# A change to a kernel

A Trainium2 kernel in raw Bass. Each change is traced through the code before it is run; then its result is given, and at the end why.

## The inputs

From the reference program:

~~~python
D_MODEL = 1024
BATCH = 1
SEQ = 512
DEPTH = 1
HEAD_DIM = 64
HEADS_PER_GROUP = 4
DILATED_GROUPS = ((128, 1), (512, 4), (2048, 16))
N_GROUPS = len(DILATED_GROUPS)
N_ATTN_HEADS = N_GROUPS * HEADS_PER_GROUP
ATTN_WIDTH = N_ATTN_HEADS * HEAD_DIM
ATTN_OUT_WIDTH = HEADS_PER_GROUP * HEAD_DIM
ROT_DIM = HEAD_DIM // 4
ROPE_THETA = 500000.0
BLOCK = 128
POOL_WINDOWS = (2, 4, 8, 16)
POOL_GROUP_WIDTH = 128
POOL_WIDTH = len(POOL_WINDOWS) * POOL_GROUP_WIDTH
N_BRANCHES = 2
IN_WIDTH = 3 * ATTN_WIDTH + POOL_WIDTH + N_BRANCHES * D_MODEL
D_FF = 2816
RMS_EPS = 1e-6
DEPTH_2 = 2
N_A_LAYERS = DEPTH_2 // 2
N_B_LAYERS = DEPTH_2 - N_A_LAYERS
RET_HEADS = 4
RET_QK_DIM = 256
RET_V_DIM = 512
RET_WIDTH = RET_HEADS * RET_V_DIM
RET_QK_WIDTH = RET_HEADS * RET_QK_DIM
RET_CHUNK = 128
ROPE_BASE = 10000.0
SB_HEADS = 8
SB_QK_DIM = 128
SB_V_DIM = 256
SB_QK_WIDTH = SB_HEADS * SB_QK_DIM
SB_WIDTH = SB_HEADS * SB_V_DIM
SB_BLOCK = 128
EPS = 1e-6
_drawn_inputs = setup_inputs
def setup_inputs(seed=0):
    out = dict(first_inputs(seed))
    for name, value in second_inputs(seed + 1).items():
        if name != "x":
            out[name + "_2"] = value
    return out
def setup_inputs(seed=0):
    import zlib
    import numpy as np
    out = dict(_drawn_inputs(seed))
    spreads = {}
    factors = {'ffn1_norm': 3.145,
     'mix_norm': 2.907,
     'pool_scale': 3.282,
     'ffn2_norm': 4.103,
     'ret_norm_post_2': 3.319,
     'kv_norm_2': 4.507,
     'sb_norm_pre_2': 4.259,
     'sb_norm_post_2': 4.973}
    for name, (base, spread) in spreads.items():
        noise = np.random.default_rng([zlib.crc32(name.encode()), seed]).standard_normal(out[name].shape)
        drawn = base * np.exp(spread * noise) if base else spread * noise
        out[name] = __import__('jax').numpy.asarray(drawn.astype(out[name].dtype))
    for name, factor in factors.items():
        out[name] = (out[name] * factor).astype(out[name].dtype)
    return out
~~~

## The kernel

This version passes the check below. Parts that the changes do not touch are left out, as marked.

~~~python
from contextlib import ExitStack, contextmanager
import numpy as np
import concourse.bass as bass
from concourse import mybir
F32 = mybir.dt.float32
F32R = mybir.dt.float32r
ALU = mybir.AluOpType
ACT = mybir.ActivationFunctionType
AX_X = mybir.AxisListType.X
P = 128
TOK = 512
D = 1024
DC = D // P
FF = 2816
FC = FF // P
BLK = P * P // P
SLAB = 16 * BLK
RING = 2
BANKS = 4
EPS = 1e-6
NEG = -1e30
N_GROUPS, GROUP_HEADS, HEAD = 3, 4, 64
DIL = 4
UNITS = 2 * DIL
KEYS = TOK + 2 * P
POOL_WINDOWS = (2, 4, 8, 16)
PAD = max(POOL_WINDOWS)
RET_HEADS, RET_KC, RET_VC = 4, 2, 4
SB_HEADS, SB_VC = 8, 2
TB = TOK // P
TRI = [TOK - P * m for m in range(TB)]
TRI_AT = [sum(TRI[:m]) for m in range(TB)]
TRI_COLS = sum(TRI)
RET_SKIP = -(TB + RET_VC + 2) % BANKS
RET_BANKS = TB + RET_VC + 2 + RET_SKIP
GAINS = ["ffn1_norm", "mix_norm", "ffn2_norm", "final_norm", "ret_norm_pre_2", "ret_norm_post_2",
# ... lines 37 to 40 left out
    def at(self, extra=0):
        return self.k + extra if self.turn is None else self.turn * self.per + (self.k + extra)
    def landed(self):
        first = 16 * (self.k // RING + 1)
        return first if self.turn is None else self.turn * (16 * self.per // RING) + first
    def next(self, by=1):
        self.k += by
        return self.at()
@contextmanager
def loop(eng, times, *steps):
    with eng.Fori(0, times) as i:
        begin = [c.k for c, _ in steps]
        for c, per in steps:
            c.turn, c.per = i, per
        yield i
        for (c, per), k in zip(steps, begin):
            assert c.k == k + per, (c.k - k, per)
            c.turn, c.k = None, k + per * times
def block_kernel(nc, dram, out):
    with ExitStack() as ctx:
        def sb(name, shape, dt=F32, scope=ctx):
            return scope.enter_context(nc.sbuf_tensor(name, shape, dt))
        def sem(name):
            return ctx.enter_context(nc.semaphore(name))
# ... lines 65 to 68 left out
        x_hi = sb("x_hi", [P, DC, TOK], F32R)
        x_lo = sb("x_lo", [P, DC, TOK], F32R)
        tmp = sb("tmp", [P, 6 * TOK])
        ssq = sb("ssq", [P, TOK])
        rstd = sb("rstd", [P, TOK])
        gains = sb("gains", [P, len(GAINS), DC])
        pool_scale = sb("pool_scale", [P, len(POOL_WINDOWS)])
        ident = sb("ident", [P, P])
        mean_d = sb("mean_d", [P, P])
        mean_v = sb("mean_v", [P, P])
        diag_neg = sb("diag_neg", [P, P])
        signs = sb("signs", [P, 3, P])
        rot_r = sb("rot_r", [P, P], F32R)
        tri_r = sb("tri_r", [P, P], F32R)
        ones_r = sb("ones_r", [P, P], F32R)
        eps = sb("eps", [P, 1])
        o_tok = rstd[:].rearrange("p (k d) -> p k d", d=HEAD)
        def t(i, width=TOK):
            return tmp[:, i * TOK:i * TOK + width]
        with ExitStack() as scope:
            g_hi = sb("g_hi", [P, FC, TOK], F32R, scope)
            g_lo = sb("g_lo", [P, FC, TOK], F32R, scope)
        with ExitStack() as scope:
            o_hi = sb("o_hi", [P, 2, TOK], F32R, scope)
            o_lo = sb("o_lo", [P, 2, TOK], F32R, scope)
            pool_hi = sb("pool_hi", [P, 4, TOK], F32R, scope)
# ... lines 95 to 113 left out
            y_ret = sb("y_ret", [P, DC, TOK], F32, scope)
# ... lines 115 to 125 left out
            y_sb = sb("y_sb", [P, DC, TOK], F32, scope)
            kv_hi = sb("kv_hi", [P, DC, TOK], F32R, scope)
            kv_lo = sb("kv_lo", [P, DC, TOK], F32R, scope)
            skq_hi = sb("skq_hi", [P, 2, TOK], F32R, scope)
            skq_lo = sb("skq_lo", [P, 2, TOK], F32R, scope)
            sv_hi = sb("sv_hi", [P, TB, 256], F32R, scope)
            sv_lo = sb("sv_lo", [P, TB, 256], F32R, scope)
# ... lines 133 to 137 left out
        acc = ctx.enter_context(nc.psum_tensor("acc", [P, BANKS, TOK], F32))
        att = ctx.enter_context(nc.psum_tensor("att", [P, BANKS, TOK], F32))
        raw_landed = [sem(f"raw_landed{i}") for i in range(RING)]
        const_landed = sem("const_landed")
        x_landed = sem("x_landed")
        mix_landed = sem("mix_landed")
        ret_landed = sem("ret_landed")
        out_landed = sem("out_landed")
# ... lines 146 to 148 left out
        seg_done = sem("seg_done")
        acc_free = sem("acc_free")
        att_full = sem("att_full")
        att_free = sem("att_free")
        fn_ready = sem("fn_ready")
# ... lines 154 to 157 left out
        val_ready = sem("val_ready")
        hi_ready = sem("hi_ready")
        op_ready = sem("op_ready")
        ssq_ready = sem("ssq_ready")
        dve_step = sem("dve_step")
        h_ready = sem("h_ready")
        block = ctx.enter_context(nc.Block())
        @block.sync
        def _(sp):
            n = Count()
            def fetch(src, cols=SLAB):
                sp.wait_ge(w_ready, n.at(1))
                slot = n.k % RING
                sp.dma_start(raw[:, slot, 0:cols], src).then_inc(raw_landed[slot], 16)
                n.next()
            def ffn(name):
                with loop(sp, FC // 2, (n, 2)) as i:
                    for j in range(2):
                        fetch(dram[name + "_up"][2 * i + j])
                with loop(sp, DC, (n, 2)) as i:
                    for j in range(2):
                        fetch(dram[name + "_down"][2 * i + j], FC // 2 * BLK)
            for c in range(DC):
                sp.dma_start(h[:, c, :], dram["x"][:, c, :]).then_inc(x_landed, 16)
            ffn("ffn1")
            for g in range(N_GROUPS):
                fetch(dram["mix_qk"][0, g])
# ... lines 185 to 210 left out
                fetch(dram["ret_head"][RET_HEADS - 1, j])
            for j in range(2):
                fetch(dram["ret_out"][RET_HEADS - 1, j])
            fetch(dram["sb_kq"][0])
            fetch(dram["sb_v"][0])
            fetch(dram["sb_g"][0])
            fetch(dram["sb_kq"][1])
            fetch(dram["sb_v"][1])
# ... lines 219 to 231 left out
        FFN_SEGS = FC * 2 + DC * 2
        MIX_SEGS = 3 * 2 + 3 * 2 + 2 * 2 + 4 + 3 * 2 + DC * 4 + DC
        @block.gpsimd
        def _(pool):
            for dst, name in ((gains, "gains"), (pool_scale, "pool_scale"), (ident, "ident"), (mean_d, "mean_d"),
                              (mean_v, "mean_v"), (diag_neg, "diag_neg"), (signs, "signs")):
                pool.dma_start(dst[:], dram[name]).then_inc(const_landed, 16)
            pool.wait_ge(seg_done, FFN_SEGS)
            for dst, name in ((rope_a, "rope_a"), (band, "band"), (classes, "classes"), (rcount, "rcount")):
                pool.dma_start(dst[:], dram[name]).then_inc(mix_landed, 16)
            pool.wait_ge(seg_done, 2 * FFN_SEGS + MIX_SEGS)
            for dst, name in ((rope_b, "rope_b"), (decay, "decay")):
                pool.dma_start(dst[:], dram[name]).then_inc(ret_landed, 16)
        @block.scalar
        def _(act):
            n, s, u, b = Count(), Count(), Count(), Count()
            val, turn = Count(), Count()
            def prep():
                slot = n.k % RING
                act.wait_ge(raw_landed[slot], n.landed())
                if s.k:
                    act.wait_ge(seg_done, s.at())
                nc.scalar.activation(w_hi[:, slot, :], raw[:, slot, :], ACT.Copy).then_inc(w_hi_ready, 1)
                n.next()
            def split_val(dst, src):
                act.wait_ge(val_ready, val.next())
                nc.scalar.activation(dst, src, ACT.Copy).then_inc(hi_ready, 1)
            def split_acc(dst, src, seg):
                act.wait_ge(seg_done, s.at(seg))
                nc.scalar.activation(dst, src, ACT.Copy).then_inc(hi_ready, 1)
            def std_of(skip=0):
                bank = b.k % BANKS
                act.wait_ge(att_full, b.next(1 + skip))
                nc.scalar.activation(t(5), att[:, bank, :], ACT.Sqrt, bias=eps[:]).then_inc(fn_ready, 1)
            def norm(dst):
                std_of()
                for c in range(DC):
                    split_val(dst[:, c, :], t(c % 4))
            def ffn():
                norm(x_hi)
                with loop(act, FC // 2, (n, 2), (s, 4), (u, 4)) as i:
                    for j in range(2):
                        prep()
                        act.wait_ge(seg_done, s.at(1))
                        nc.scalar.activation(t(j), acc[:, u.k % BANKS, :], ACT.Silu).then_inc(fn_ready, 1)
                        act.wait_ge(acc_free, u.at(BANKS + 2))
                        nc.scalar.activation(g_hi[:, 2 * i + j, :], t(2 + j), ACT.Copy).then_inc(hi_ready, 1)
                        s.next(2)
                        u.next(2)
                with loop(act, DC // 4, (n, 8), (s, 8), (u, 4)):
                    for j in range(8):
                        prep()
                        s.next()
                    u.next(4)
            act.wait_ge(const_ready, 1)
            prep()
            ffn()
            norm(x_hi)
            def rope_split(o):
                split_acc(stage_hi[:, o * TOK:(o + 1) * TOK], acc[:, u.k % BANKS, :], 1)
                s.next()
                u.next()
# ... lines 294 to 368 left out
                    s.next(2)
                u.next(4)
            ffn()
            std_of()
            norm(x_hi)
            def rope_split_b(o):
                for c in range(RET_KC):
                    split_val(rqk_hi[:, o, c, :], t(2 * c))
# ... lines 377 to 394 left out
            def ret_body(last):
                ret_v(0)
                for m in range(TB):
                    act.wait_ge(att_free, b.next() + BANKS)
                    nc.scalar.activation(rs_hi[:, TRI_AT[m]:TRI_AT[m] + TRI[m]], t(m, TRI[m]),
                                         ACT.Copy).then_inc(hi_ready, 1)
                ret_v(1)
                gate(r_gate[:, 0:2, :])
                b.next(RET_VC)
                gate(r_gate[:, 2:4, :])
                b.next()
                if not last:
                    prep()
                    s.next(2)
                std_of(RET_SKIP)
                if not last:
                    prep()
                    s.next(2)
                    u.next(4)
                for c in range(RET_VC):
                    split_val(rv_hi[:, c, :], r_out[:, c, :])
                if not last:
                    for o in range(2):
                        rope_split_b(o)
                for j in range(2):
                    prep()
                    s.next(4)
                    u.next(4)
# ... lines 423 to 425 left out
                ret_body(False)
            ret_body(True)
            std_of()
            std_of()
            for c in range(DC):
                split_val(x_hi[:, c, :], t(2 * (c % 2)))
                split_val(kv_hi[:, c, :], t(2 * (c % 2) + 1))
            def sb_kq():
                prep()
                for o in range(2):
                    split_acc(skq_hi[:, o, :], acc[:, u.k % BANKS, :], 1)
                    s.next()
                    u.next()
            def sb_v():
                prep()
                for o in range(2):
                    split_acc(sv_hi[:, 2 * o:2 * o + 2, :],
                              acc[:, u.k % BANKS, :].rearrange("p (k c) -> p k c", k=2), 1)
                    s.next()
                    u.next()
# ... lines 446 to 462 left out
            def sb_body(first, last):
                prep()
                sb_soft()
                s.next(2)
                if not first:
                    prep()
                for o in range(2):
                    act.wait_ge(acc_free, u.next() + BANKS)
                    nc.scalar.activation(s_gate[:, o, :], s_gate[:, o, :], ACT.Silu).then_inc(fn_ready, 1)
                if not first:
                    s.next(DC)
                    u.next(DC)
                sb_weights()
                if not last:
                    sb_kq()
                sb_gated()
                if not last:
                    sb_v()
            act_step, step = sem("act_step"), Count()
            sb_kq()
            sb_v()
            sb_body(True, False)
            with loop(act, SB_HEADS // 2 - 1, (n, 8), (s, 28), (u, 28), (b, 2 * (2 * TB + SB_VC)),
                      (val, 4), (step, 4)):
                for j in range(2):
                    sb_body(False, False)
            sb_body(False, True)
            std_of()
        @block.vector
        def _(dve):
            n, s, u, b = Count(), Count(), Count(), Count()
            fn, hi, step, sq, prob, mix, op = (Count() for _ in range(7))
            tt = nc.vector.tensor_tensor
            stt = nc.vector.scalar_tensor_tensor
            def prep():
                slot = n.k % RING
                dve.wait_ge(w_hi_ready, n.at(1))
                tt(w_lo[:, slot, :], raw[:, slot, :], w_hi[:, slot, :].bitcast(F32), ALU.subtract).then_inc(w_ready, 1)
                n.next()
            def link(ins):
                ins.then_inc(dve_step, 1)
                dve.wait_ge(dve_step, step.next())
            def low(dst, src, hi_part, done=op_ready):
                dve.wait_ge(hi_ready, hi.next())
                tt(dst, src, hi_part.bitcast(F32), ALU.subtract).then_inc(done, 1)
                if done is op_ready:
                    op.next()
            def settle():
                dve.wait_ge(op_ready, op.at())
            def add_square(src, first):
                if first:
                    tt(ssq[:], src, src, ALU.mult).then_inc(ssq_ready, 1)
                else:
                    dve.wait_ge(ssq_ready, sq.at())
                    link(tt(t(4), src, src, ALU.mult))
                    tt(ssq[:], ssq[:], t(4), ALU.add).then_inc(ssq_ready, 1)
                sq.next()
            def rstd_of(skip=0):
                dve.wait_ge(fn_ready, fn.next())
                nc.vector.reciprocal(rstd[:], t(5)).then_inc(att_free, 1 + skip)
                dve.wait_ge(att_free, b.next(1 + skip) + BANKS)
            def norm(gain, dst_hi, dst_lo):
                rstd_of()
                for c in range(DC + 1):
                    if c < DC:
                        stt(t(c % 4), h[:, c, :], gains[:, gain, c:c + 1], rstd[:], ALU.mult, ALU.mult).then_inc(val_ready, 1)
                    if c:
                        low(dst_lo[:, c - 1, :], t((c - 1) % 4), dst_hi[:, c - 1, :])
            def ffn(gain):
                norm(gain, x_hi, x_lo)
                with loop(dve, FC // 2, (n, 2), (s, 4), (u, 4), (fn, 2), (hi, 2), (op, 2)) as i:
                    for j in range(2):
                        prep()
                        dve.wait_ge(fn_ready, fn.next())
                        dve.wait_ge(seg_done, s.next(2))
                        tt(t(2 + j), t(j), acc[:, (u.k + 1) % BANKS, :], ALU.mult).then_inc(acc_free, 2)
                        u.next(2)
                        low(g_lo[:, 2 * i + j, :], t(2 + j), g_hi[:, 2 * i + j, :])
                nc.vector.memset(ssq[:], 0.0).then_inc(ssq_ready, 1)
                sq.next()
                with loop(dve, DC // 4, (n, 8), (s, 8), (u, 4), (step, 4), (sq, 4)) as i:
                    for j in range(4):
                        prep()
                        prep()
                        dve.wait_ge(seg_done, s.next(2))
                        stt(h[:, 4 * i + j, :], acc[:, u.k % BANKS, :], 0.5, h[:, 4 * i + j, :],
                            ALU.mult, ALU.add).then_inc(acc_free, 1)
                        dve.wait_ge(acc_free, u.next() + BANKS)
                        add_square(h[:, 4 * i + j, :], False)
            nc.vector.memset(eps[:], EPS).then_inc(w_ready, RING)
            dve.wait_ge(const_landed, 7 * 16)
            nc.vector.tensor_copy(rot_r[:], signs[:, 0, :]).then_inc(acc_free, BANKS)
            nc.vector.tensor_copy(tri_r[:], signs[:, 1, :]).then_inc(att_free, BANKS)
            nc.vector.tensor_copy(ones_r[:], signs[:, 2, :]).then_inc(const_ready, 1)
            dve.wait_ge(const_ready, 1)
            dve.wait_ge(x_landed, 16 * DC)
            for c in range(DC):
                add_square(h[:, c, :], c == 0)
            prep()
            ffn(0)
            norm(1, x_hi, x_lo)
            dve.wait_ge(mix_landed, 4 * 16)
            def rope_split(o):
                cols = slice(o * TOK, (o + 1) * TOK)
                settle()
                low(stage_lo[:, cols], acc[:, u.k % BANKS, :], stage_hi[:, cols])
                tt(t(o), acc[:, u.k % BANKS, :], rope_a[:, 0, :], ALU.mult).then_inc(acc_free, 1)
                s.next()
                u.next()
# ... lines 572 to 690 left out
            with loop(dve, DC // 4, (n, 2), (s, 4), (u, 4), (step, 4), (sq, 4)) as i:
                for j in range(2):
                    prep()
                    for o in range(2):
                        c = 4 * i + (2 * j + o)
                        dve.wait_ge(seg_done, s.next())
                        tt(h[:, c, :], acc[:, u.k % BANKS, :], h[:, c, :], ALU.add).then_inc(acc_free, 1)
                        dve.wait_ge(acc_free, u.next() + BANKS)
                        add_square(h[:, c, :], False)
            ffn(2)
            rstd_of()
            for c in range(DC):
                link(stt(h[:, c, :], h[:, c, :], gains[:, 3, c:c + 1], rstd[:], ALU.mult, ALU.mult))
                add_square(h[:, c, :], c == 0)
            norm(4, x_hi, x_lo)
            dve.wait_ge(ret_landed, 2 * 16)
            def rope_products(o):
                dve.wait_ge(seg_done, s.next(2))
                settle()
                x1, x2 = acc[:, u.k % BANKS, :], acc[:, (u.k + 1) % BANKS, :]
# ... lines 711 to 740 left out
            def ret_body(head, last):
# ... lines 742 to 789 left out
                for j in range(2):
                    prep()
                    for o in range(4):
                        c = 4 * j + o
                        dve.wait_ge(seg_done, s.next())
                        tt(y_ret[:, c, :], acc[:, u.k % BANKS, :], y_ret[:, c, :], ALU.add).then_inc(acc_free, 1)
                        u.next()
            link(nc.vector.memset(y_ret[:], 0.0))
            for o in range(2):
                ret_rope(o)
            with loop(dve, RET_HEADS - 1, (n, 8), (s, 20), (u, 20), (b, RET_BANKS), (fn, RET_VC + 1),
                      (hi, 4 + TB + RET_VC + 2 * RET_KC), (step, 2 + 3 + 1), (sq, RET_VC),
                      (op, TB + 1 + RET_VC + 2 * RET_KC)) as head:
                ret_body(head, False)
            ret_body(RET_HEADS - 1, True)
            def post_norm(y, gain, final):
                dve.wait_ge(acc_free, u.at(BANKS))
                for c in range(DC):
                    add_square(y[:, c, :], c == 0)
                rstd_of()
                for c in range(DC):
                    link(stt(t(c % 4), y[:, c, :], gains[:, gain, c:c + 1], rstd[:], ALU.mult, ALU.mult))
                    if final:
                        tt(h[:, c, :], h[:, c, :], t(c % 4), ALU.add).then_inc(h_ready, 1)
                    else:
                        link(tt(h[:, c, :], h[:, c, :], t(c % 4), ALU.add))
                        add_square(h[:, c, :], c == 0)
            post_norm(y_ret, 5, False)
            rstd_of()
            for c in range(DC + 1):
                if c < DC:
                    settle()
                    for k, gain in enumerate((7, 6)):
                        stt(t(2 * (c % 2) + k), h[:, c, :], gains[:, gain, c:c + 1], rstd[:], ALU.mult,
                            ALU.mult).then_inc(val_ready, 1)
                if c:
                    low(x_lo[:, c - 1, :], t(2 * ((c - 1) % 2)), x_hi[:, c - 1, :])
                    low(kv_lo[:, c - 1, :], t(2 * ((c - 1) % 2) + 1), kv_hi[:, c - 1, :])
            link(nc.vector.memset(y_sb[:], 0.0))
            def sb_kq():
                prep()
                for o in range(2):
                    low(skq_lo[:, o, :], acc[:, u.k % BANKS, :], skq_hi[:, o, :], acc_free)
                    s.next()
                    u.next()
            def sb_v():
                prep()
                for o in range(2):
                    low(sv_lo[:, 2 * o:2 * o + 2, :], acc[:, u.k % BANKS, :].rearrange("p (k c) -> p k c", k=2),
                        sv_hi[:, 2 * o:2 * o + 2, :], acc_free)
                    s.next()
                    u.next()
            def sb_out(first, last):
                for c in range(first, last):
                    dve.wait_ge(seg_done, s.next())
                    tt(y_sb[:, c, :], acc[:, u.k % BANKS, :], y_sb[:, c, :], ALU.add).then_inc(acc_free, 1)
                    u.next()
            SCALE = float(P) ** -0.5
# ... lines 848 to 888 left out
                if not last:
                    sb_v()
            sb_kq()
            sb_v()
            sb_body(True, False)
            with loop(dve, SB_HEADS // 2 - 1, (n, 8), (s, 28), (u, 28), (b, 2 * (2 * TB + SB_VC)),
                      (fn, 2 * (1 + SB_VC)), (hi, 2 * (2 + SB_VC + 4)), (op, 2 * (2 + SB_VC))):
                for j in range(2):
                    sb_body(False, False)
            sb_body(False, True)
            sb_out(0, DC)
            post_norm(y_sb, 8, True)
        @block.tensor
        def _(pe):
            n, u, b = Count(), Count(), Count()
# ... lines 904 to 906 left out
            def slab():
                pe.wait_ge(w_ready, n.at(RING + 1))
                slot = n.k % RING
                n.next()
                return lambda i, width=BLK: (w_hi[:, slot, i * width:(i + 1) * width],
                                             w_lo[:, slot, i * width:(i + 1) * width])
# ... lines 913 to 916 left out
            def side_bank():
                pe.wait_ge(att_free, b.at(1))
                b.next()
                return att[:, (b.k - 1) % BANKS, :]
            def passes(dst, still, move, first, last):
                mm(dst, still[0], move[0], start=first, stop=False)
                mm(dst, still[0], move[1], start=False, stop=False)
                return mm(dst, still[1], move[0], start=False, stop=last)
            def project(w, first_block, x, chunks=DC, wait=None):
                dst = bank()
                for c in range(chunks):
                    if wait is not None:
                        pe.wait_ge(op_ready, op.at(wait - op.k + c + 1))
                    last = passes(dst, w(first_block + c), (x[0][:, c, :], x[1][:, c, :]), c == 0, c == chunks - 1)
                last.then_inc(seg_done, 1)
            def values(x, blocks):
                w = slab()
                for k in range(TB):
                    if k % 2 == 0:
                        dst = bank()
                    for c in range(DC):
                        last = passes(dst[:, 256 * (k % 2):256 * (k % 2) + 256],
                                      (x[0][:, c, blocks[k]], x[1][:, c, blocks[k]]), w(c, 256), c == 0, c == DC - 1)
                    if k % 2:
                        last.then_inc(seg_done, 1)
            def mean_square(skip=0, mean=mean_d):
                pe.wait_ge(ssq_ready, sq.at())
                dst = side_bank()
                b.next(skip)
                mm(dst, mean[:], ssq[:], start=True, stop=True).then_inc(att_full, 1 + skip)
            x = (x_hi, x_lo)
            def pair(wait=None):
                w = slab()
                dst = bank(), bank()
                for c in range(DC):
                    if wait is not None:
                        pe.wait_ge(op_ready, wait + c + 1)
                    for o in range(2):
                        last = passes(dst[o], w(o * DC + c), (x[0][:, c, :], x[1][:, c, :]), c == 0, c == DC - 1)
                        if c == DC - 1:
                            last.then_inc(seg_done, 1)
            def ffn(adds):
                sq.next(adds)
                mean_square()
                at = op.k
                op.next(DC)
                with loop(pe, FC // 2, (n, 2), (u, 4), (op, 2)):
                    for j in range(2):
                        pair(at if j == 0 else None)
                    op.next(2)
                with loop(pe, DC // 4, (n, 8), (u, 4)):
                    for j in range(4):
                        dst = bank()
                        for half in range(2):
                            w = slab()
                            k0 = half * FC // 2
                            if j == 0:
                                pe.wait_ge(op_ready, op.at(k0 + FC // 2 - FC))
                            for k in range(FC // 2):
                                last = passes(dst, w(k), (g_hi[:, k0 + k, :], g_lo[:, k0 + k, :]),
                                              k0 + k == 0, k0 + k == FC - 1)
                            last.then_inc(seg_done, 1)
# ... lines 979 to 1087 left out
            with loop(pe, DC // 4, (n, 2), (u, 4)):
                for j in range(2):
                    w = slab()
                    project(w, 0, (m_hi, m_lo), wait=at if j == 0 else None)
                    project(w, DC, (m_hi, m_lo))
            ffn(1 + DC)
            sq.next(1 + DC)
            mean_square()
            sq.next(DC)
            mean_square()
            op.next(DC)
            pe.wait_ge(op_ready, op.at())
            def ret_body(last):
                values(x, plain)
                pe.wait_ge(op_ready, op.at())
                for m in range(TB):
                    dst = side_bank()
                    for c in range(RET_KC):
                        ins = passes(dst[:, 0:TRI[m]], (rqk_hi[:, 1, c, plain[m]], rqk_lo[:, 1, c, plain[m]]),
                                     (rqk_hi[:, 0, c, P * m:], rqk_lo[:, 0, c, P * m:]), c == 0, c == RET_KC - 1)
                    ins.then_inc(att_full, 1)
                values(x, plain)
                pair()
                op.next(TB)
                pe.wait_ge(op_ready, op.at())
                pe.wait_ge(acc_free, u.at(BANKS - 2))
                for c in range(RET_VC):
                    dst = side_bank()
                    for m in range(TB):
                        cols = slice(TRI_AT[m], TRI_AT[m] + TRI[m])
                        ins = passes(dst[:, P * m:], (rv_hi[:, m, P * c:P * c + P], rv_lo[:, m, P * c:P * c + P]),
                                     (rs_hi[:, cols], rs_lo[:, cols]), m == 0, m == TB - 1)
                    ins.then_inc(att_full, 1)
                pair()
                pe.wait_ge(op_ready, op.next())
                mm(side_bank(), mean_v[:], t(4), start=True, stop=True).then_inc(att_full, 1)
                if not last:
                    pair()
                sq.next(RET_VC)
                mean_square(RET_SKIP, mean_v)
                if not last:
                    pair()
                normed = op.k
                op.next(RET_VC)
                if not last:
                    op.next(2 * RET_KC)
                for j in range(2):
                    w = slab()
                    for o in range(4):
                        project(w, 4 * o, (rv_hi, rv_lo), 4, wait=normed if j + o == 0 else None)
            for o in range(2):
                pair()
                op.next(RET_KC)
            pe.wait_ge(op_ready, op.at())
            with loop(pe, RET_HEADS - 1, (n, 8), (u, 20), (b, RET_BANKS), (op, TB + 1 + RET_VC + 2 * RET_KC),
                      (sq, RET_VC)):
                ret_body(False)
            ret_body(True)
            for c in range(2):
                sq.next(DC)
                mean_square()
            op.next(2 * DC)
            pe.wait_ge(op_ready, op.at())
            kv = (kv_hi, kv_lo)
            def sb_kq():
                w = slab()
                project(w, 0, kv)
                project(w, DC, x)
            def sb_out():
                pe.wait_ge(op_ready, op.at())
                w = slab()
                for c in range(DC):
                    project(w, SB_VC * c, (so_hi, so_lo), SB_VC)
            def sb_body(first, last):
                pe.wait_ge(acc_free, u.at(BANKS - 2))
                for m in range(TB):
                    passes(side_bank()[:, 0:TRI[m]], (skq_hi[:, 0, plain[m]], skq_lo[:, 0, plain[m]]),
                           (skq_hi[:, 1, P * m:], skq_lo[:, 1, P * m:]), True, True).then_inc(att_full, 1)
                pair()
                if not first:
                    sb_out()
                pe.wait_ge(op_ready, op.next())
                for m in range(TB):
                    dst = side_bank()
                    for k in range(m, TB):
                        cols = slice(TRI_AT[k], TRI_AT[k] + TRI[k])
                        still = tri_r if k == m else ones_r
                        mm(dst[:, P * (k - m):TRI[m]], still[:], sp_hi[:, cols], start=k == m, stop=False)
                        ins = mm(dst[:, P * (k - m):TRI[m]], still[:], sp_lo[:, cols], start=False, stop=k == TB - 1)
                    ins.then_inc(att_full, 1)
                if not last:
                    sb_kq()
                pe.wait_ge(op_ready, op.next())
                pe.wait_ge(acc_free, u.at(BANKS - 2 - (0 if first else DC) - (0 if last else 2)))
                for d in range(SB_VC):
                    dst = side_bank()
                    for m in range(TB):
                        cols = slice(TRI_AT[m], TRI_AT[m] + TRI[m])
                        ins = passes(dst[:, P * m:], (sv_hi[:, m, P * d:P * d + P], sv_lo[:, m, P * d:P * d + P]),
                                     (sp_hi[:, cols], sp_lo[:, cols]), m == 0, m == TB - 1)
                    ins.then_inc(att_full, 1)
                if not last:
                    values(kv, plain)
                op.next(SB_VC)
            sb_kq()
            values(kv, plain)
            sb_body(True, False)
            with loop(pe, SB_HEADS // 2 - 1, (n, 8), (u, 28), (b, 2 * (2 * TB + SB_VC)), (op, 2 * (2 + SB_VC))):
                for j in range(2):
# ... lines 1197 to 1241 left out
    kv, sbi, sbo = a["w_kv_2"], a["sb_w_in_2"][0], tiles(a["sb_w_out_2"][0])
# ... lines 1243 to 1277 left out
    first = np.arange(1, PAD + 1, dtype=f)
# ... lines 1279 to 1287 left out
def kernel(**inputs):
# ... lines 1289 to 1293 left out
    arrays, dram = {}, {}
    for name, a in laid.items():
        a = np.ascontiguousarray(a)
        arrays[f"in_{name}"] = a
        dram[name] = nc.dram_tensor(f"in_{name}", a.shape, mybir.dt.from_np(a.dtype), kind="ExternalInput").ap()
    out = nc.dram_tensor("result", (P, DC, TOK), F32, kind="ExternalOutput").ap()
# ... lines 1300 to 1303 left out
~~~

## The check

Each version is built for the chip and then run in the instruction-level simulator with its race detector on. The run must end, and the outputs must be finite and agree with the reference within bounds. A version can fail by a data race, a semaphore race, a deadlock, NaN or inf, wrong values, a read of memory that it has not written, or a refusal by the build. The simulator fills memory that was never written with NaN and refuses most reads of bytes that still belong to an earlier tile.

## Change 1, to the kernel above

~~~diff
--- before.py
+++ after.py
@@ -77,17 +77,22 @@
         mean_d = sb("mean_d", [P, P])
         mean_v = sb("mean_v", [P, P])
         diag_neg = sb("diag_neg", [P, P])
-        signs = sb("signs", [P, 3, P])
         rot_r = sb("rot_r", [P, P], F32R)
         tri_r = sb("tri_r", [P, P], F32R)
         ones_r = sb("ones_r", [P, P], F32R)
         eps = sb("eps", [P, 1])
+        signs = tmp[:, 4 * TOK:4 * TOK + 3 * P].rearrange("p (k c) -> p k c", k=3)
         o_tok = rstd[:].rearrange("p (k d) -> p k d", d=HEAD)
         def t(i, width=TOK):
             return tmp[:, i * TOK:i * TOK + width]
         with ExitStack() as scope:
             g_hi = sb("g_hi", [P, FC, TOK], F32R, scope)
             g_lo = sb("g_lo", [P, FC, TOK], F32R, scope)
+            gsq = sb("gsq", [P, TOK], F32, scope)
+            mean_eps = sb("mean_eps", [P, P], F32, scope)
+            gain_sq = sb("gain_sq", [P, DC], F32, scope)
+            gain_ret = sb("gain_ret", [P, DC], F32, scope)
+            eps_sq = sb("eps_sq", [P, 1], F32, scope)
         with ExitStack() as scope:
             o_hi = sb("o_hi", [P, 2, TOK], F32R, scope)
             o_lo = sb("o_lo", [P, 2, TOK], F32R, scope)
@@ -139,7 +144,7 @@
         att = ctx.enter_context(nc.psum_tensor("att", [P, BANKS, TOK], F32))
         raw_landed = [sem(f"raw_landed{i}") for i in range(RING)]
         const_landed = sem("const_landed")
-        x_landed = sem("x_landed")
+        x_landed = [sem(f"x_landed{c}") for c in range(DC)]
         mix_landed = sem("mix_landed")
         ret_landed = sem("ret_landed")
         out_landed = sem("out_landed")
@@ -158,6 +163,7 @@
         val_ready = sem("val_ready")
         hi_ready = sem("hi_ready")
         op_ready = sem("op_ready")
+        sq_ready = sem("sq_ready")
         ssq_ready = sem("ssq_ready")
         dve_step = sem("dve_step")
         h_ready = sem("h_ready")
@@ -178,7 +184,7 @@
                     for j in range(2):
                         fetch(dram[name + "_down"][2 * i + j], FC // 2 * BLK)
             for c in range(DC):
-                sp.dma_start(h[:, c, :], dram["x"][:, c, :]).then_inc(x_landed, 16)
+                sp.dma_start(h[:, c, :], dram["x"][:, c, :]).then_inc(x_landed[c], 16)
             ffn("ffn1")
             for g in range(N_GROUPS):
                 fetch(dram["mix_qk"][0, g])
@@ -211,8 +217,8 @@
                 fetch(dram["ret_head"][RET_HEADS - 1, j])
             for j in range(2):
                 fetch(dram["ret_out"][RET_HEADS - 1, j])
+            fetch(dram["sb_v"][0])
             fetch(dram["sb_kq"][0])
-            fetch(dram["sb_v"][0])
             fetch(dram["sb_g"][0])
             fetch(dram["sb_kq"][1])
             fetch(dram["sb_v"][1])
@@ -235,7 +241,7 @@
         def _(pool):
             for dst, name in ((gains, "gains"), (pool_scale, "pool_scale"), (ident, "ident"), (mean_d, "mean_d"),
                               (mean_v, "mean_v"), (diag_neg, "diag_neg"), (signs, "signs")):
-                pool.dma_start(dst[:], dram[name]).then_inc(const_landed, 16)
+                pool.dma_start(dst if name == "signs" else dst[:], dram[name]).then_inc(const_landed, 16)
             pool.wait_ge(seg_done, FFN_SEGS)
             for dst, name in ((rope_a, "rope_a"), (band, "band"), (classes, "classes"), (rcount, "rcount")):
                 pool.dma_start(dst[:], dram[name]).then_inc(mix_landed, 16)
@@ -259,10 +265,14 @@
             def split_acc(dst, src, seg):
                 act.wait_ge(seg_done, s.at(seg))
                 nc.scalar.activation(dst, src, ACT.Copy).then_inc(hi_ready, 1)
-            def std_of(skip=0):
+            def std_of(skip=0, bias=eps):
                 bank = b.k % BANKS
                 act.wait_ge(att_full, b.next(1 + skip))
-                nc.scalar.activation(t(5), att[:, bank, :], ACT.Sqrt, bias=eps[:]).then_inc(fn_ready, 1)
+                nc.scalar.activation(t(5), att[:, bank, :], ACT.Sqrt, bias=bias[:]).then_inc(fn_ready, 1)
+            def square(c, src):
+                if c >= 4:
+                    act.wait_ge(ssq_ready, sq.at(c - 3))
+                nc.scalar.activation(t(c % 4), src, ACT.Square).then_inc(sq_ready, 1)
             def norm(dst):
                 std_of()
                 for c in range(DC):
@@ -283,8 +293,13 @@
                         prep()
                         s.next()
                     u.next(4)
+            sq = Count()
+            for c in range(DC):
+                act.wait_ge(x_landed[c], 16)
+                square(c, h[:, c, :])
+            sq.next(DC + 2 * (1 + DC) + 1 + DC + RET_HEADS * RET_VC + DC)
+            prep()
             act.wait_ge(const_ready, 1)
-            prep()
             ffn()
             norm(x_hi)
             def rope_split(o):
@@ -369,8 +384,10 @@
                     s.next(2)
                 u.next(4)
             ffn()
+            std_of(bias=eps_sq)
+            for c in range(DC):
+                split_val(x_hi[:, c, :], t(c % 4))
             std_of()
-            norm(x_hi)
             def rope_split_b(o):
                 for c in range(RET_KC):
                     split_val(rqk_hi[:, o, c, :], t(2 * c))
@@ -426,10 +443,19 @@
                 ret_body(False)
             ret_body(True)
             std_of()
-            std_of()
             for c in range(DC):
-                split_val(x_hi[:, c, :], t(2 * (c % 2)))
-                split_val(kv_hi[:, c, :], t(2 * (c % 2) + 1))
+                act.wait_ge(val_ready, val.next())
+                nc.scalar.activation(y_ret[:, c, :], h[:, c, :], ACT.Square).then_inc(sq_ready, 1)
+            norm(kv_hi)
+            prep()
+            for c in range(2):
+                split_val(x_hi[:, c, :], t(c % 4))
+            for k in range(TB):
+                split_acc(sv_hi[:, k, :], acc[:, u.k % BANKS, 0:256], 1)
+                s.next()
+                u.next()
+            for c in range(2, DC):
+                split_val(x_hi[:, c, :], t(c % 4))
             def sb_kq():
                 prep()
                 for o in range(2):
@@ -480,18 +506,20 @@
                     sb_v()
             act_step, step = sem("act_step"), Count()
             sb_kq()
-            sb_v()
             sb_body(True, False)
             with loop(act, SB_HEADS // 2 - 1, (n, 8), (s, 28), (u, 28), (b, 2 * (2 * TB + SB_VC)),
                       (val, 4), (step, 4)):
                 for j in range(2):
                     sb_body(False, False)
             sb_body(False, True)
+            for c in range(DC):
+                act.wait_ge(acc_free, u.next() + BANKS)
+                square(c, y_sb[:, c, :])
             std_of()
         @block.vector
         def _(dve):
             n, s, u, b = Count(), Count(), Count(), Count()
-            fn, hi, step, sq, prob, mix, op = (Count() for _ in range(7))
+            fn, hi, step, sq, prob, mix, op, squared = (Count() for _ in range(8))
             tt = nc.vector.tensor_tensor
             stt = nc.vector.scalar_tensor_tensor
             def prep():
@@ -509,27 +537,38 @@
                     op.next()
             def settle():
                 dve.wait_ge(op_ready, op.at())
-            def add_square(src, first):
+            def add_square(src, first, weight=None):
                 if first:
                     tt(ssq[:], src, src, ALU.mult).then_inc(ssq_ready, 1)
                 else:
                     dve.wait_ge(ssq_ready, sq.at())
                     link(tt(t(4), src, src, ALU.mult))
+                    if weight is not None:
+                        stt(gsq[:], t(4), weight, gsq[:], ALU.mult, ALU.add)
                     tt(ssq[:], ssq[:], t(4), ALU.add).then_inc(ssq_ready, 1)
+                sq.next()
+            def sum_square(c):
+                dve.wait_ge(sq_ready, squared.next())
+                if c == 0:
+                    nc.vector.tensor_copy(ssq[:], t(0)).then_inc(ssq_ready, 1)
+                else:
+                    dve.wait_ge(ssq_ready, sq.at())
+                    tt(ssq[:], ssq[:], t(c % 4), ALU.add).then_inc(ssq_ready, 1)
                 sq.next()
             def rstd_of(skip=0):
                 dve.wait_ge(fn_ready, fn.next())
                 nc.vector.reciprocal(rstd[:], t(5)).then_inc(att_free, 1 + skip)
                 dve.wait_ge(att_free, b.next(1 + skip) + BANKS)
-            def norm(gain, dst_hi, dst_lo):
+            def norm_chunks(gain, dst_hi, dst_lo, first=0, last=DC):
+                settle()
+                for c in range(first, last + 1):
+                    if c < last:
+                        stt(t(c % 4), h[:, c, :], gain[:, c:c + 1], rstd[:], ALU.mult, ALU.mult).then_inc(val_ready, 1)
+                    if c > first:
+                        low(dst_lo[:, c - 1, :], t((c - 1) % 4), dst_hi[:, c - 1, :])
+            def ffn(gain, final=False):
                 rstd_of()
-                for c in range(DC + 1):
-                    if c < DC:
-                        stt(t(c % 4), h[:, c, :], gains[:, gain, c:c + 1], rstd[:], ALU.mult, ALU.mult).then_inc(val_ready, 1)
-                    if c:
-                        low(dst_lo[:, c - 1, :], t((c - 1) % 4), dst_hi[:, c - 1, :])
-            def ffn(gain):
-                norm(gain, x_hi, x_lo)
+                norm_chunks(gains[:, gain, :], x_hi, x_lo)
                 with loop(dve, FC // 2, (n, 2), (s, 4), (u, 4), (fn, 2), (hi, 2), (op, 2)) as i:
                     for j in range(2):
                         prep()
@@ -538,6 +577,8 @@
                         tt(t(2 + j), t(j), acc[:, (u.k + 1) % BANKS, :], ALU.mult).then_inc(acc_free, 2)
                         u.next(2)
                         low(g_lo[:, 2 * i + j, :], t(2 + j), g_hi[:, 2 * i + j, :])
+                if final:
+                    link(nc.vector.memset(gsq[:], 0.0))
                 nc.vector.memset(ssq[:], 0.0).then_inc(ssq_ready, 1)
                 sq.next()
                 with loop(dve, DC // 4, (n, 8), (s, 8), (u, 4), (step, 4), (sq, 4)) as i:
@@ -548,19 +589,19 @@
                         stt(h[:, 4 * i + j, :], acc[:, u.k % BANKS, :], 0.5, h[:, 4 * i + j, :],
                             ALU.mult, ALU.add).then_inc(acc_free, 1)
                         dve.wait_ge(acc_free, u.next() + BANKS)
-                        add_square(h[:, 4 * i + j, :], False)
+                        add_square(h[:, 4 * i + j, :], False, gain_sq[:, bass.ds(4 * i + j, 1)] if final else None)
             nc.vector.memset(eps[:], EPS).then_inc(w_ready, RING)
+            for c in range(DC):
+                sum_square(c)
             dve.wait_ge(const_landed, 7 * 16)
             nc.vector.tensor_copy(rot_r[:], signs[:, 0, :]).then_inc(acc_free, BANKS)
             nc.vector.tensor_copy(tri_r[:], signs[:, 1, :]).then_inc(att_free, BANKS)
             nc.vector.tensor_copy(ones_r[:], signs[:, 2, :]).then_inc(const_ready, 1)
             dve.wait_ge(const_ready, 1)
-            dve.wait_ge(x_landed, 16 * DC)
-            for c in range(DC):
-                add_square(h[:, c, :], c == 0)
             prep()
             ffn(0)
-            norm(1, x_hi, x_lo)
+            rstd_of()
+            norm_chunks(gains[:, 1, :], x_hi, x_lo)
             dve.wait_ge(mix_landed, 4 * 16)
             def rope_split(o):
                 cols = slice(o * TOK, (o + 1) * TOK)
@@ -697,12 +738,19 @@
                         tt(h[:, c, :], acc[:, u.k % BANKS, :], h[:, c, :], ALU.add).then_inc(acc_free, 1)
                         dve.wait_ge(acc_free, u.next() + BANKS)
                         add_square(h[:, c, :], False)
-            ffn(2)
+            final, ret = gains[:, 3, :], gains[:, 4, :]
+            tt(gain_sq[:], final, final, ALU.mult)
+            tt(gain_ret[:], final, ret, ALU.mult)
+            nc.vector.memset(eps_sq[:], EPS * EPS)
+            link(nc.vector.tensor_scalar(mean_eps[:], mean_d[:], EPS, None, ALU.mult))
+            ffn(2, True)
+            rstd_of()
+            norm_chunks(gain_ret[:], x_hi, x_lo)
+            settle()
             rstd_of()
             for c in range(DC):
-                link(stt(h[:, c, :], h[:, c, :], gains[:, 3, c:c + 1], rstd[:], ALU.mult, ALU.mult))
-                add_square(h[:, c, :], c == 0)
-            norm(4, x_hi, x_lo)
+                ins = stt(h[:, c, :], h[:, c, :], final[:, c:c + 1], rstd[:], ALU.mult, ALU.mult)
+            link(ins)
             dve.wait_ge(ret_landed, 2 * 16)
             def rope_products(o):
                 dve.wait_ge(seg_done, s.next(2))
@@ -794,6 +842,9 @@
                         dve.wait_ge(seg_done, s.next())
                         tt(y_ret[:, c, :], acc[:, u.k % BANKS, :], y_ret[:, c, :], ALU.add).then_inc(acc_free, 1)
                         u.next()
+                        if last:
+                            dve.wait_ge(acc_free, u.at(BANKS))
+                            add_square(y_ret[:, c, :], c == 0)
             link(nc.vector.memset(y_ret[:], 0.0))
             for o in range(2):
                 ret_rope(o)
@@ -802,29 +853,26 @@
                       (op, TB + 1 + RET_VC + 2 * RET_KC)) as head:
                 ret_body(head, False)
             ret_body(RET_HEADS - 1, True)
-            def post_norm(y, gain, final):
-                dve.wait_ge(acc_free, u.at(BANKS))
-                for c in range(DC):
-                    add_square(y[:, c, :], c == 0)
+            def post_norm(y, gain, done):
                 rstd_of()
-                for c in range(DC):
-                    link(stt(t(c % 4), y[:, c, :], gains[:, gain, c:c + 1], rstd[:], ALU.mult, ALU.mult))
-                    if final:
-                        tt(h[:, c, :], h[:, c, :], t(c % 4), ALU.add).then_inc(h_ready, 1)
-                    else:
-                        link(tt(h[:, c, :], h[:, c, :], t(c % 4), ALU.add))
-                        add_square(h[:, c, :], c == 0)
-            post_norm(y_ret, 5, False)
+                for c in range(DC + 1):
+                    if c < DC:
+                        stt(t(c % 4), y[:, c, :], gains[:, gain, c:c + 1], rstd[:], ALU.mult, ALU.mult).then_inc(dve_step, 1)
+                        step.next()
+                    if c:
+                        dve.wait_ge(dve_step, step.at(-1 if c < DC else 0))
+                        tt(h[:, c - 1, :], h[:, c - 1, :], t((c - 1) % 4), ALU.add).then_inc(done, 1)
+            settle()
+            post_norm(y_ret, 5, val_ready)
             rstd_of()
-            for c in range(DC + 1):
-                if c < DC:
-                    settle()
-                    for k, gain in enumerate((7, 6)):
-                        stt(t(2 * (c % 2) + k), h[:, c, :], gains[:, gain, c:c + 1], rstd[:], ALU.mult,
-                            ALU.mult).then_inc(val_ready, 1)
-                if c:
-                    low(x_lo[:, c - 1, :], t(2 * ((c - 1) % 2)), x_hi[:, c - 1, :])
-                    low(kv_lo[:, c - 1, :], t(2 * ((c - 1) % 2) + 1), kv_hi[:, c - 1, :])
+            norm_chunks(gains[:, 6, :], kv_hi, kv_lo)
+            prep()
+            norm_chunks(gains[:, 7, :], x_hi, x_lo, 0, 2)
+            for k in range(TB):
+                low(sv_lo[:, k, :], acc[:, u.k % BANKS, 0:256], sv_hi[:, k, :], acc_free)
+                s.next()
+                u.next()
+            norm_chunks(gains[:, 7, :], x_hi, x_lo, 2)
             link(nc.vector.memset(y_sb[:], 0.0))
             def sb_kq():
                 prep()
@@ -889,15 +937,19 @@
                 if not last:
                     sb_v()
             sb_kq()
-            sb_v()
             sb_body(True, False)
             with loop(dve, SB_HEADS // 2 - 1, (n, 8), (s, 28), (u, 28), (b, 2 * (2 * TB + SB_VC)),
                       (fn, 2 * (1 + SB_VC)), (hi, 2 * (2 + SB_VC + 4)), (op, 2 * (2 + SB_VC))):
                 for j in range(2):
                     sb_body(False, False)
             sb_body(False, True)
-            sb_out(0, DC)
-            post_norm(y_sb, 8, True)
+            settle()
+            for c in range(DC):
+                sb_out(c, c + 1)
+                if c:
+                    sum_square(c - 1)
+            sum_square(DC - 1)
+            post_norm(y_sb, 8, h_ready)
         @block.tensor
         def _(pe):
             n, u, b = Count(), Count(), Count()
@@ -1092,11 +1144,13 @@
                     project(w, DC, (m_hi, m_lo))
             ffn(1 + DC)
             sq.next(1 + DC)
+            pe.wait_ge(ssq_ready, sq.at())
+            dst = side_bank()
+            mm(dst, mean_d[:], gsq[:], start=True, stop=False)
+            mm(dst, mean_eps[:], ssq[:], start=False, stop=True).then_inc(att_full, 1)
             mean_square()
-            sq.next(DC)
-            mean_square()
+            normed = op.k
             op.next(DC)
-            pe.wait_ge(op_ready, op.at())
             def ret_body(last):
                 values(x, plain)
                 pe.wait_ge(op_ready, op.at())
@@ -1136,18 +1190,19 @@
                     for o in range(4):
                         project(w, 4 * o, (rv_hi, rv_lo), 4, wait=normed if j + o == 0 else None)
             for o in range(2):
-                pair()
+                pair(normed if o == 0 else None)
                 op.next(RET_KC)
-            pe.wait_ge(op_ready, op.at())
             with loop(pe, RET_HEADS - 1, (n, 8), (u, 20), (b, RET_BANKS), (op, TB + 1 + RET_VC + 2 * RET_KC),
                       (sq, RET_VC)):
                 ret_body(False)
             ret_body(True)
-            for c in range(2):
-                sq.next(DC)
-                mean_square()
-            op.next(2 * DC)
-            pe.wait_ge(op_ready, op.at())
+            sq.next(DC)
+            mean_square()
+            dst = side_bank()
+            for c in range(DC):
+                pe.wait_ge(sq_ready, DC + c + 1)
+                ins = mm(dst, mean_d[:], y_ret[:, c, :], start=c == 0, stop=c == DC - 1)
+            ins.then_inc(att_full, 1)
             kv = (kv_hi, kv_lo)
             def sb_kq():
                 w = slab()
@@ -1189,8 +1244,19 @@
                 if not last:
                     values(kv, plain)
                 op.next(SB_VC)
-            sb_kq()
-            values(kv, plain)
+            w = slab()
+            dst = [bank() for k in range(TB)]
+            for c in range(DC):
+                pe.wait_ge(op_ready, op.next())
+                for k in range(TB):
+                    last = passes(dst[k][:, 0:256], (kv_hi[:, c, plain[k]], kv_lo[:, c, plain[k]]), w(c, 256),
+                                  c == 0, c == DC - 1)
+                    if c == DC - 1:
+                        last.then_inc(seg_done, 1)
+            w = slab()
+            project(w, 0, kv)
+            project(w, DC, x, wait=op.k)
+            op.next(DC)
             sb_body(True, False)
             with loop(pe, SB_HEADS // 2 - 1, (n, 8), (u, 28), (b, 2 * (2 * TB + SB_VC)), (op, 2 * (2 + SB_VC))):
                 for j in range(2):
~~~

### Trace

1. Hunks in order.
- `signs` becomes a view of t(4); FFN scope gains `gsq`, `mean_eps`, `gain_sq`, `gain_ret`, `eps_sq`.
- `x_landed` becomes eight semaphores; `sq_ready` is new.
- SP fetches `sb_v[0]` before `sb_kq[0]`; gpsimd loads the `signs` view.
- ACT: `std_of` takes a bias; `square` writes t(c%4) and increments `sq_ready`; the opening squares h, `prep` moves up.
- ACT: after FFN 2, two `std_of` calls surround the splits; after retention, h squares go to `y_ret`, then kv, sv and x splits; at the end, squares of `y_sb`.
- DVE: count `squared`, weighted `add_square`, `sum_square`, `norm_chunks`, `ffn(final)`, constants for the fused norm, squares of `y_ret` in the last head, new `post_norm`, closing `sum_square` calls.
- PE: two-matmul fused mean, per-chunk waits, eight matmuls over `y_ret`, four-bank sv projection.

2. Space, bytes per partition, taking h as 16384 and raw, w_hi, w_lo as 16384 each (their lines are left out, sizes follow from use). These make 65536; x_hi/x_lo 32768; tmp 12288; ssq and rstd 4096; gains 288 for nine; pool_scale 16; four F32 squares 2048; three F32R squares 1536; eps 4: 118580. FFN scope: 2*45056 + 2048 + 512 + 32 + 32 + 4 = 92740. Total 211320, under 212992, the roughly 208 KiB the Trainium skill's SBUF page calls usable. Small padding fits in the remaining about 1,500 bytes.

3. Is `signs` overwritten before its copies? The opening squares use t(0) to t(3), never t(4). DVE copies after `const_landed` reaches 7*16, then waits `const_ready`. The first printed t(4) write is in the FFN's down loop, behind that wait.

4. Opening sum. ACT waits `x_landed[c]` and squares; `sq_ready` goes 1..8. DVE waits `squared.next()` = 1..8. For c=4 ACT waits `ssq_ready` >= 1, so t(0) has been consumed; for c=7 it waits 4, so t(3) has. Ordered both ways. Afterwards `squared.k` = 8.

5. ACT's own sq then advances by 8+18+1+8+16+8 = 59. DVE's additions up to the end of retention: 8 opening, 9 for FFN 1, 9 for the mixer (PE uses `ffn(1 + DC)`), 9 for FFN 2, 16 for four heads, 8 for y_ret: 59. The count agrees.

6. Fused norm. With r the first rstd, mean((h g r)^2)+eps divided by r^2 is mean(g^2 h^2) + eps*mean(h^2) + eps^2. The two matmuls with `gsq` and `mean_eps` plus bias `eps_sq` give that. `link` on the tensor_scalar covers the earlier constants in DVE's FIFO. Each gsq update precedes the ssq addition carrying `ssq_ready`; the next chunk and PE wait on that. One link per chunk keeps (step, 4). One bank holds the start/stop pair, and no other group opens in it.

7. Could the gpsimd load of `rope_b` and `decay`, released at `2 * FFN_SEGS + MIX_SEGS`, overwrite gsq or its neighbours? The release precedes PE's gsq matmul. The retention layout is left out, so this stays open and carries no weight.

8. Between the two `std_of` calls: t(5) is rewritten after ACT's eighth `split_val`, whose value followed the first reciprocal. DVE's `settle` then precedes the second rstd. PE's first `pair(normed)` waits per chunk for eight low parts, so the removed wait before the retention head is covered; `ret_body` waits `op.at()` again.

9. y_ret reuse. `post_norm` reads y_ret[c], completes it through `dve_step`, then adds into h[c] and increments `val_ready`; ACT takes that count before writing y_ret[c]. PE waits `sq_ready` at DC + c + 1 = 9..16. Its last matmul raises `att_full`, and ACT's `std_of` waits for it before writing kv_hi. An overlap of y_ret with the later scope is therefore ordered. `sq_ready` now stands at 16.

10. First sv projection. SP, ACT, DVE and PE all take sv before kq. PE waits `op.next()` for eight kv chunks; four banks raise seg_done four times; ACT splits four and DVE frees four through `low(..., acc_free)`. ACT does two x splits before sv, matching `norm_chunks(..., 0, 2)`, then six more. The x projection waits `op.k` + 1..8. No wait cycle appears.

11. Closing sum. ACT does `act.wait_ge(acc_free, u.next() + BANKS)` and `square(c, y_sb[:, c, :])`, raising `sq_ready` to 17..24. DVE runs `sb_out(c, c + 1)` then `sum_square(c - 1)`, with `dve.wait_ge(sq_ready, squared.next())`. What value does it wait for? The only advances of `squared` are in `sum_square`; the name is introduced by this change, so no unaltered left-out line advances it. It is still 8, so the waits are 9..16.

12. Those values were reached by the y_ret squares in step 9. By hand: c=0 waits 9 with the semaphore already at 16, and `tensor_copy(ssq[:], t(0))` can start before ACT's square of y_sb[0] ends. Middle, c=3: wait 12, also met; t(3) is unprotected. Last, c=7: wait 16, while its own square raises it to 24.

13. Does another line order these? `sb_out(c)` waits `seg_done`, raised by PE, whose closing projections wait on operands, weights and banks, not on ACT's closing squares. The `ssq_ready` wait is DVE's own semaphore. ACT's `ssq_ready` wait for c>=4 orders ACT behind DVE, the other direction. Nothing makes DVE wait for ACT's write of t(c%4). The Trainium skill's overview says engines run in parallel and meet only through semaphores.

14. Consequence: ACT's write of t(0) and DVE's read of t(0) are unordered in every schedule, and the same holds for all eight chunks. Wrong sums could follow, but the race detector meets the unordered pair first. Each wait is met by one engine's increments alone, so the fault is not a semaphore race, and early satisfaction cannot hang.

15. Weighing: steps 11 to 14 give a certain fault, the missing advance of `squared` by DC over the y_ret squares. The open layout question in step 7 would also be a data race. The forecast is a data race on tmp between ACT's closing squares and DVE's `sum_square`.

Verdict before the run: it fails with a data race (chance of passing: 4 in 100).

### Result

The version failed with a data race.

~~~text
RaceCondition: Single-core race (core 0)
READ(skq_hi) without proper synchronization with prior op WRITE(skq_hi) which is Activation instruction #499, but this READ is only synchronized with Activation instructions through #497.
Prior Instruction I-1448 : ACT Activation wait:S[seg_done]>=271 out=[dt.float32r@skq_hi_set:[[1024, 128], [1, 512]]] in=[dt.float32@acc_set+1024:[[2048, 128], [1, 512]], 0, 1, 0] func=ActivationFunctionType.Copy  update:S[hi_ready]++1
Current Instruction I-8443 :  PE Matmult wait:S[att_free]>=102 out=[dt.float32@att_set+512:[[2048, 128], [1, 512]]] in=[dt.float32r@skq_hi_set+512:[[1024, 128], [1, 512]], dt.float32r@skq_hi_set:[[1024, 128], [1, 128]]] start_tensor_calc=True stop_tensor_calc=False tile_size=(128, 128) tile_position=(0, 0) 
~~~

## Trying a fix

PE I-8443, the first score matmul of `sb_body(True, False)`, reads both halves of `skq_hi`, but knows ACT only through #497. I-1448, ACT #499, writes half 0 from `acc_set+1024` in `sb_kq`. PE guards that read with `pe.wait_ge(acc_free, u.at(BANKS - 2))`, which leaves the two newest banks unfreed. Before the change those belonged to `values`; now kq is projected after sv, so they are kq's own. The wait proves only that the sv banks are free. The first body must wait for all banks: each kq bank is freed by the `low` that follows ACT's split. Later bodies still come after a body that ends with `values`, so `BANKS - 2` stays right there. Separately, `squared` stays 8, as steps 11 and 12 found; it must skip the DC squares of h written into `y_ret`.

~~~diff
--- before.py
+++ after.py
@@ -865,4 +865,5 @@
             settle()
             post_norm(y_ret, 5, val_ready)
+            squared.next(DC)
             rstd_of()
             norm_chunks(gains[:, 6, :], kv_hi, kv_lo)
@@ -1215,5 +1216,5 @@
                     project(w, SB_VC * c, (so_hi, so_lo), SB_VC)
             def sb_body(first, last):
-                pe.wait_ge(acc_free, u.at(BANKS - 2))
+                pe.wait_ge(acc_free, u.at(BANKS - (0 if first else 2)))
                 for m in range(TB):
                     passes(side_bank()[:, 0:TRI[m]], (skq_hi[:, 0, plain[m]], skq_lo[:, 0, plain[m]]),
~~~

The first body now waits until DVE has made both `skq_lo` halves, hence after both ACT splits. DVE needs nothing from that body's scores to free those banks, so no cycle arises. The closing sums wait `sq_ready` at 17 to 24, exactly what ACT raises, while ACT's wait for chunk 4 needs only the first sum. Both edits add no memory. The risk is a further fault in left-out lines, such as PE's closing count, or rounding of the fused norm. Chance of passing: 84 in 100.

The patched version passed the check.

The run confirms the two edits together, in the simulator and not on a chip; neither was tested alone. The patch cures both faults: the first head's wait now covers the four operand halves that its scores read, and the closing waits count ACT's own squares. Every matmul of the scores reads from both kq banks' results; the first reads only the `skq_hi` halves, yet waits for the `skq_lo` halves too, as it did before the change. The patch keeps the whole change. The passing run bears out the counts in left-out lines, for the simulator only.

## Why change 1 failed

With U banks taken, PE's wait for U + k demands U - (BANKS - k) frees, because DVE starts `acc_free` at `BANKS`. Before the change `values(kv, plain)` owned the two exempt banks. A count meant for later increments must first skip the earlier ones, as `squared` must. Both rules come from the code. A chip could be harmed: the Trainium skill's big-picture page calls unsynchronised access by parallel engines a real hazard.

The trace in hindsight. The forecast of a data race was right, but its cause was not the one reported: steps 11 to 14 rest on `squared`, while the message names `skq_hi`. The `squared` fault is real by the code: the waits are 9..16 where 17..24 are needed. The patched version removes it with `squared.next(DC)`; alone it was not run.

Step 15 is false in "The forecast is a data race on tmp": the reported pair is earlier in the program. Step 10 noted sv before kq and followed the sv banks to their frees, but did not follow the split of kq's result and never tested `u.at(BANKS - 2)` in the new order.

The patched version keeps step 7's gpsimd release, so that doubt closes for the simulator only. Step 7 rested on a left-out layout, and step 2 took h's size from use.

To carry over. When a change reorders producers that share a bank counter, recount every later wait of the form "all but the last k banks" and name which producer's banks the k now leaves out.
